# A change to a kernel

A Trainium2 kernel in Tile. Each change is traced through the code before it is run; then its result is given, and at the end why.

## The inputs

From the reference program:

~~~python
D_MODEL = 1024
BATCH = 1
SEQ = 1024
DEPTH = 2
CTX_LEN = 256
GRID_W = 64
N_MIXERS = 4
MLP_HIDDEN = 4 * D_MODEL
N_MOD = 6
NORM_EPS = 1e-6
NEG_INF = -1e30
ATTN_HEADS = 16
ATTN_KV_HEADS = 4
ATTN_GROUP = ATTN_HEADS // ATTN_KV_HEADS
HEAD_DIM = D_MODEL // ATTN_HEADS
WINDOW = 128
ATTN_BLOCK = 128
ROPE_BASE = 10000.0
ROPE_AXIS_DIM = HEAD_DIM // 2
ROPE_FREQS = ROPE_AXIS_DIM // 2
GLA_HEADS = 4
GLA_KEY_DIM = D_MODEL // 2
GLA_VAL_DIM = D_MODEL
GLA_DK = GLA_KEY_DIM // GLA_HEADS
GLA_DV = GLA_VAL_DIM // GLA_HEADS
GLA_GATE_RANK = 16
GLA_TAU = 16.0
SCAN_CHUNK = 64
RWKV_HEAD_SIZE = 64
RWKV_HEADS = D_MODEL // RWKV_HEAD_SIZE
RWKV_DECAY_RANK = 64
RWKV_AAA_RANK = 64
RWKV_GATE_RANK = 128
RWKV_LN_EPS = 64e-5
L2_EPS = 1e-12
HGRN_EXPAND = 128
HGRN_HEADS = D_MODEL // HGRN_EXPAND
HGRN_FORGET_DIM = HGRN_HEADS * HGRN_EXPAND
HGRN_IN_DIM = D_MODEL // HGRN_HEADS
N_ATTN_LAYERS = (DEPTH + 3) // N_MIXERS
N_GLA_LAYERS = (DEPTH + 2) // N_MIXERS
~~~

The reference program's inputs, by name, type and shape:

~~~text
x: float32 [1, 1024, 1024]
c: float32 [1, 1024]
ctx: float32 [1, 256, 1024]
c_ctx: float32 [1024]
w_mod: float32 [2, 1024, 6144]
b_mod: float32 [2, 6144]
g_pre_mix: float32 [2, 1024]
g_post_mix: float32 [2, 1024]
g_pre_mlp: float32 [2, 1024]
g_post_mlp: float32 [2, 1024]
w_mlp_in: float32 [2, 1024, 4096]
w_mlp_out: float32 [2, 4096, 1024]
attn_w_qkv: float32 [1, 1024, 1536]
attn_w_o: float32 [1, 1024, 1024]
attn_sink: float32 [1, 16]
gla_w_in: float32 [1, 1024, 3072]
gla_w_gate_down: float32 [1, 2, 1024, 16]
gla_w_gate_up: float32 [1, 2, 16, 512]
gla_gate_bias: float32 [1, 2, 512]
gla_g_norm: float32 [1, 256]
gla_w_o: float32 [1, 1024, 1024]
rwkv_mix: float32 [0, 6, 1024]
rwkv_w_rkv: float32 [0, 3, 1024, 1024]
rwkv_w0: float32 [0, 2, 1024]
rwkv_w_down: float32 [0, 2, 1024, 64]
rwkv_w_up: float32 [0, 2, 64, 1024]
rwkv_a0: float32 [0, 2, 1024]
rwkv_a_down: float32 [0, 2, 1024, 64]
rwkv_a_up: float32 [0, 2, 64, 1024]
rwkv_g_down: float32 [0, 1024, 128]
rwkv_g_up: float32 [0, 128, 1024]
rwkv_k_k: float32 [0, 1024]
rwkv_k_a: float32 [0, 1024]
rwkv_r_k: float32 [0, 16, 64]
rwkv_ln_w: float32 [0, 1024]
rwkv_ln_b: float32 [0, 1024]
rwkv_w_o: float32 [0, 1024, 1024]
hgrn_w_in: float32 [0, 1024, 3072]
hgrn_w_f: float32 [0, 2, 1024, 1024]
hgrn_lb: float32 [2, 1024]
hgrn_g_norm: float32 [0, 128]
hgrn_w_o: float32 [0, 1024, 1024]
~~~

## The kernel

This version passes the check below. Parts that the changes do not touch are left out, as marked.

~~~python
import math
from contextlib import ExitStack
import numpy as np
import concourse.bass as bass
import concourse.tile as tile
from concourse import mybir
from concourse.masks import make_identity
F32 = mybir.dt.float32
F32R = mybir.dt.float32r
AF = mybir.ActivationFunctionType
ALU = mybir.AluOpType
PSUM = bass.MemoryType.PSUM
DRAM = bass.MemoryType.DRAM
P = 128
D = 1024
KT = D // P
SEQ = 1024
CTX = 256
NC_T = CTX // P
NL_T = SEQ // P
NT = NC_T + NL_T
HID = 4096
HEADS = 16
KVH = 4
HD = 64
GRID_W = 64
EPS = 1e-6
BIG = 1e30
GH = 4
DK = 128
DV = 256
RANK = 16
TAU = 16.0
SLOTS = 45
LAG_T = 3
LAG_O = 4
class Acts:
    def __init__(self, kb, groups):
        self.kb, self.groups = kb, groups
        self.at = {i: (g, n) for g, grp in enumerate(groups) for n, i in enumerate(grp)}
        self.slots = [None] * len(groups)
    def alloc(self, g):
        if self.slots[g] is None:
            w = P * len(self.groups[g])
            per = 1024 // w
            self.slots[g] = [
                [self.kb.u((P, per, w), F32R, f"a{part}") for _ in range(KT // per)] for part in "hl"
            ]
        return self.slots[g]
    def pieces(self, i):
        g, n = self.at[i]
        sl = self.alloc(g)
        per = KT // len(sl[0])
        ts = slice(P * n, P * (n + 1))
        return [(per * j, per * (j + 1), sl[0][j][:, :, ts], sl[1][j][:, :, ts]) for j in range(len(sl[0]))]
    def group(self, g, k):
        sl = self.slots[g]
        per = KT // len(sl[0])
        return tuple(sl[part][k // per][:, k % per, :] for part in range(2))
    def tile(self, i, k):
        g, n = self.at[i]
        return tuple(a[:, P * n : P * (n + 1)] for a in self.group(g, k))
class Weights:
    def __init__(self, one):
        self.one, self.got = one, []
    def load(self, n=1):
        for _ in range(min(n, KT - len(self.got))):
            self.got.append(self.one(len(self.got)))
    def __getitem__(self, k):
        self.load(k + 1 - len(self.got))
        return self.got[k]
class Backbone:
    def __init__(self, es, tc, t, out):
        self.tc, self.nc, self.t, self.out = tc, tc.nc, t, out
        self.n = 0
        self.cp = es.enter_context(tc.tile_pool(name="cp", bufs=1))
        self.sm = es.enter_context(tc.tile_pool(name="sm", bufs=4))
        self.up = es.enter_context(tc.tile_pool(name="up", bufs=SLOTS))
        self.hp = es.enter_context(tc.tile_pool(name="hp", bufs=6))
        self.pp = es.enter_context(tc.tile_pool(name="pp", bufs=1, space=PSUM))
        self.dp = es.enter_context(tc.tile_pool(name="dp", bufs=1, space=DRAM))
    def nm(self, s):
        self.n += 1
        return f"{s}_{self.n}"
    def u(self, shape=(P, 1024), dt=F32, s="u"):
        free = int(np.prod(shape[1:]))
        tl = self.up.tile([P, 1024], dt, tag="u", name=self.nm(s))
        if len(shape) == 3:
            return tl[:, :free].rearrange("p (a b) -> p a b", a=shape[1])
        return tl[:, :free]
    def half(self, s="h", dt=F32):
        return self.hp.tile([P, 512], dt, tag="half", name=self.nm(s))
    def small(self, w, s="sm"):
        return self.sm.tile([P, w], F32, tag=f"s{w}", name=self.nm(s), bufs=12 if w == 2 else 6)
    def const(self, shape, s, dt=F32, tag=None):
        return self.cp.tile(list(shape), dt, tag=tag or s, name=s)
    def ps2(self, s="s"):
        return self.pp.tile([P, 1024], F32, tag="s", name=self.nm(s), bufs=2)
    def ps1(self, s="b"):
        return self.pp.tile([P, 512], F32, tag="b", name=self.nm(s), bufs=4)
    def split(self, src, hi, lo):
        self.nc.scalar.copy(hi, src)
        self.nc.vector.tensor_tensor(lo, src, hi.bitcast(F32), op=ALU.subtract)
    def weight(self, srcs, s="w"):
        raw = self.u(s=s + "r")
        for sl, ap in srcs:
            dst = raw[sl] if not callable(sl) else sl(raw)
            self.nc.sync.dma_start(dst, ap)
        hi, lo = self.u(dt=F32R, s=s + "h"), self.u(dt=F32R, s=s + "l")
        self.split(raw, hi, lo)
        return hi, lo
    def mm3(self, out, a, b, start, stop):
        mm = self.nc.tensor.matmul
        mm(out, a[0], b[0], start=start, stop=False)
        mm(out, a[0], b[1], start=False, stop=False)
        mm(out, a[1], b[0], start=False, stop=stop)
    def rms(self, x, junk):
        ss = self.small(1, "ss")
        self.nc.scalar.activation(junk, x, AF.Square, accum_out=ss)
        return self.rstd(ss, 1, 1.0 / D)
    def rstd(self, ss, w, inv_n):
        nc = self.nc
        r = self.small(w, "rs")
        nc.gpsimd.tensor_scalar(r, ss, inv_n, EPS, ALU.mult, ALU.add)
        nc.gpsimd.tensor_tensor(r, r, self.mhalf[:, :w], op=ALU.pow)
        return r
    def consts(self):
# ... lines 128 to 132 left out
        nc.gpsimd.memset(self.mhalf, -0.5)
        crow = self.half("crow")[:16, :P]
        nc.sync.dma_start(crow[0:8, :], t["c"].rearrange("o (k p) -> (o k) p", p=P))
        nc.sync.dma_start(crow[8:16, :], t["c_ctx"].rearrange("(k p) -> k p", p=P))
        self.xs = [self.x_in(0), self.x_in(1)]
        rows = self.half("rows")[:40, :P]
        nc.sync.dma_start(rows[0:16, :], t["g_pre_mix"].rearrange("l (k p) -> (l k) p", p=P))
        brows = self.half("brows")[:96, :P]
        nc.sync.dma_start(brows, t["b_mod"].rearrange("l (k p) -> (l k) p", p=P))
        nc.sync.dma_start(rows[16:32, :], t["g_pre_mlp"].rearrange("l (k p) -> (l k) p", p=P))
        nc.sync.dma_start(rows[32:40, :], t["gla_gate_bias"].rearrange("o d (k p) -> (o d k) p", p=P))
        sg = self.half("sg")[:16, :P]
        nc.scalar.activation(sg, crow, AF.Exp, scale=-1.0)
        nc.vector.tensor_scalar(sg, sg, 1.0, None, ALU.add)
        nc.vector.reciprocal(sg, sg)
        nc.vector.tensor_mul(crow, crow, sg)
        pc = self.ps1()
        nc.tensor.transpose(pc[:, 0:16], crow, self.ident[:16, :16])
        nc.tensor.transpose(pc[:, 16:56], rows, self.ident[:40, :40])
        nc.tensor.transpose(pc[:, 56:152], brows, self.ident[:96, :96])
        self.cT = self.const([P, 2 * KT + 30], "cT")
        nc.gpsimd.memset(self.cT, 0.0)
        nc.vector.tensor_copy(
            self.cT[:, : 2 * KT].rearrange("p (k s) -> p k s", s=2), pc[:, 0:16].rearrange("p (s k) -> p k s", s=2)
        )
        self.cols = self.const([P, 40], "cols")
        nc.vector.tensor_copy(self.cols, pc[:, 16:56])
        self.bcol = self.const([P, 2, 48], "bcol")
        nc.vector.tensor_copy(self.bcol, pc[:, 56:152].rearrange("p (l c) -> p l c", l=2))
    def mod_start(self, l, g):
        nc, t = self.nc, self.t
        st = {"l": l, "g": g, "k": 0, "ps": self.ps1("mod")}
        if g:
            j0, key = ((0, "g_post_mix"), (2, "g_post_mlp"))[g - 1]
            for n, src in (("brow", t["b_mod"][l : l + 1, 2048 * g + 512 * j0 :]), ("gp", t[key][l : l + 1])):
                rows = self.half(n)
                nc.gpsimd.memset(rows, 0.0)
                for j in range(2):
                    r = 32 * (j0 + j)
                    one = src[:, 512 * j : 512 * (j + 1)]
                    nc.sync.dma_start(rows[r : r + 2, :], one.rearrange("o n -> (o n)").partition_broadcast(2))
                st[n] = rows
        return st
    def mod_step(self, st):
        nc = self.nc
        k, g, l = st["k"], st["g"], st["l"]
        wm = []
        for h in range(2):
            raw = self.u(s="wm")
            c0 = 2048 * g + 1024 * h
            nc.sync.dma_start(raw, self.t["w_mod"][l, P * k : P * (k + 1), c0 : c0 + 1024])
            wm.append(raw)
        for j in range(4):
            nc.tensor.matmul(
                st["ps"][32 * j : 32 * (j + 1), :],
                self.cT[:, 2 * k : 2 * k + 32],
                wm[j // 2][:, 512 * (j % 2) : 512 * (j % 2 + 1)],
                start=(k == 0),
                stop=(k == KT - 1),
                tile_position=(0, 32 * j),
            )
        st["k"] += 1
        if st["k"] == KT:
            self.mod_end(st)
    def mod_end(self, st):
        nc, t = self.nc, self.t
        l, g = st["l"], st["g"]
        m = self.half("mod")
        nc.scalar.copy(m, st["ps"])
        pc = self.ps1("modT")
        for c in range(4):
            nc.tensor.transpose(pc[:, P * c : P * (c + 1)], m[:, P * c : P * (c + 1)], self.ident)
        mt = self.const([P, 4, 4, 2], f"mt{l}{g}")
        bias = self.bcol[:, l, 16 * g : 16 * (g + 1)].rearrange("p (j c) -> p j c", j=4)
        nc.vector.tensor_tensor(
            mt, pc.rearrange("p (c j s) -> p j c s", c=4, j=4)[:, :, :, 0:2],
            bias.unsqueeze(3).to_broadcast([P, 4, 4, 2]), op=ALU.add,
        )
        self.mt[l, g] = mt
        if g:
            gm = self.const([P, 512], f"gm{g}")
            nc.gpsimd.tensor_tensor(gm, m, st["brow"], op=ALU.add)
            nc.gpsimd.tensor_tensor(gm, gm, st["gp"], op=ALU.mult)
            self.gm[l, g] = gm
        if g == 0:
            self.pre[l, 0] = self.modcols(l, 0, mt[:, 0:2], mt[:, 2:4])
        if g == 2:
            self.pre[l, 1] = self.modcols(l, 1, self.mt[l, 1][:, 2:4], mt[:, 0:2])
    def mod_first(self):
        nc = self.nc
        G, S = (self.const([P, 2, KT], f"{n}00") for n in "GS")
# ... lines 224 to 226 left out
        w = self.t["w_mod"][0].rearrange("(k p) n -> p k n", p=P)
        def load(c):
            wm = [self.u((P, KT, P), s="wm") for _ in range(2)]
            for j in range(2):
                nc.sync.dma_start(wm[j], w[:, :, D * j + P * c : D * j + P * (c + 1)])
            return wm
        def step(c, wm):
            ps = self.ps1("mod")
            for k in range(KT):
                for j in range(2):
                    nc.tensor.matmul(
                        ps[32 * j : 32 * (j + 1), :P], self.cT[:, 2 * k : 2 * k + 32], wm[j][:, k, :],
                        start=(k == 0), stop=(k == KT - 1), tile_position=(0, 32 * j),
                    )
            m = self.half("mod")[:64, :P]
            nc.scalar.copy(m, ps[:64, :P])
            return m
        def turn(c, m):
            pc = self.ps1("modT")[:, :64]
            nc.tensor.transpose(pc, m, self.ident[:64, :64])
            nc.vector.tensor_scalar(G[:, :, c], pc[:, 32:34], b1[:, c : c + 1], self.cols[:, c : c + 1], ALU.add, ALU.mult)
            nc.vector.tensor_scalar(S[:, :, c], pc[:, 0:2], self.bcol[:, 0, c : c + 1], None, ALU.add)
        return load, step, turn
    def modcols(self, l, which, shift, scale):
        nc = self.nc
        G = self.const([P, 2, KT], f"G{l}{which}")
        S = self.const([P, 2, KT], f"S{l}{which}")
        c0 = 16 * which + 8 * l
        gcol = self.cols[:, c0 : c0 + 8]
        for s in range(2):
            sc = scale.rearrange("p j c s -> p s (j c)")[:, s, :]
            nc.vector.scalar_tensor_tensor(G[:, s, :], sc, 1.0, gcol, ALU.add, ALU.mult)
            nc.vector.tensor_copy(S[:, s, :], shift.rearrange("p j c s -> p s (j c)")[:, s, :])
        return G, S
    def gate_rows(self, l, which, s):
        nc = self.nc
        gm = self.gm[l, 1 + which]
        row = self.u(s="grow")
        for j in range(2):
            r = 32 * (2 * which + j) + s
            pb = self.ps1("grow")
            nc.tensor.matmul(pb, self.ident[:, r : r + 1].to_broadcast([P, P]), gm, start=True, stop=True)
            nc.scalar.copy(row[:, 512 * j : 512 * (j + 1)], pb)
        return row
    def normed(self, x, junk=None):
        nc = self.nc
        xn = self.u(s="xn") if junk is None else x
        if junk is not None:
            x3 = x.rearrange("p (a b) -> p a b", a=junk.shape[1])
        r = self.rms(x, xn) if junk is None else self.rms(x3, junk)
        nc.vector.tensor_scalar(xn, x, r, None, ALU.mult)
        return xn
    def modulated(self, xn, l, which, s, dst):
        nc = self.nc
        G, S = self.pre[l, which]
# ... lines 282 to 299 left out
    def post_norm(self, y, x, grow):
        nc = self.nc
        r = self.rms(y, self.junk)
        o = self.u(s="xo")
        nc.vector.tensor_tensor(o, y, grow, op=ALU.mult)
        nc.vector.scalar_tensor_tensor(o, o, r, x, ALU.mult, ALU.add)
        return o
    def x_in(self, i):
        t = self.t
        x = self.u(s="x")
        src = t["ctx"][0, P * i : P * (i + 1), :] if i < NC_T else t["x"][0, P * (i - NC_T) : P * (i - NC_T + 1), :]
        self.nc.sync.dma_start(x, src)
        return x
    def attn_consts(self):
        nc, t = self.nc, self.t
        self.rope = self.const([P, 768], "rope")[:, :512].rearrange("p (c t f) -> p c t f", c=2, t=NL_T)
# ... lines 316 to 323 left out
        self.mask = self.const([P, 768], "mask")
# ... lines 325 to 333 left out
    def qkv_weights(self, k):
        w = self.t["attn_w_qkv"][0]
        self.wq.append(self.weight([(slice(None), w[P * k : P * (k + 1), 0:1024])], "wq"))
        if k % 2 == 0:
            src = w[P * k : P * (k + 2), 1024:1536].rearrange("(a p) n -> p a n", p=P)
            hi, lo = self.weight([(lambda r: r.rearrange("p (a n) -> p a n", a=2), src)], "wkv")
            for a in range(2):
                self.wkv.append((hi[:, 512 * a : 512 * (a + 1)], lo[:, 512 * a : 512 * (a + 1)]))
    def qkv_mm(self, h, i, k, pq, pkv):
        a, wq = h.tile(i, k), self.wq[k]
        for n in range(2):
            sl = slice(512 * n, 512 * (n + 1))
            self.mm3(pq[:, sl], a, (wq[0][:, sl], wq[1][:, sl]), k == 0, k == KT - 1)
        self.mm3(pkv, a, self.wkv[k], k == 0, k == KT - 1)
    def first_tiles(self, xs, h, pre):
        nc = self.nc
        load, step, turn = self.mod_first()
        self.wq, self.wkv = [], []
        wm = [load(0)]
        xT = [self.u((P, 4, 2 * P), s="xT") for _ in range(2)]
        junk = h.alloc(0)[0][0]
        xn = [self.normed(xs.pop(0), junk) for _ in range(2)]
        for i in range(2):
            for q in range(2):
                pt = self.ps1("xt")
                for k in range(4):
                    kk = 4 * q + k
                    nc.tensor.transpose(pt[:, P * k : P * (k + 1)], xn[i][:, P * kk : P * (kk + 1)], self.ident)
                nc.scalar.copy(xT[q][:, :, P * i : P * (i + 1)], pt.rearrange("p (k t) -> p k t", k=4))
        pq, pkv = [self.ps2("q") for _ in range(2)], [self.ps1("kv") for _ in range(2)]
        G, S = self.pre[0, 0]
        def operand(k):
            t = self.half("h")[:, : 2 * P]
            nc.vector.tensor_scalar(t, xT[k // 4][:, k % 4, :], G[:, 1, k : k + 1], S[:, 1, k : k + 1], ALU.mult, ALU.add)
            self.split(t, *h.group(0, k))
        m = step(0, wm[0])
        self.qkv_weights(0)
        wm.append(load(1))
        turn(0, m)
        operand(0)
        for k in range(KT):
            if k + 1 < KT:
                m = step(k + 1, wm[k + 1])
                self.qkv_weights(k + 1)
            if k + 2 < KT:
                wm.append(load(k + 2))
            self.qkv_mm(h, 0, k, pq[0], pkv[0])
            if k + 1 < KT:
                turn(k + 1, m)
                operand(k + 1)
            else:
                nxt = pre(2)
            if k == KT - 3:
                xs += [self.x_in(2), self.x_in(3)]
            self.qkv_mm(h, 1, k, pq[1], pkv[1])
        return pq, pkv, nxt
    def qkv_tile(self, i, h):
        pq, pkv = self.ps2("q"), self.ps1("kv")
        for k in range(KT):
            self.qkv_mm(h, i, k, pq, pkv)
        self.qkv_out(i, pq, pkv)
    def qkv_out(self, i, pq, pkv):
        nc = self.nc
        q = self.u(s="q")
        nc.scalar.activation(q, pq, AF.Copy, scale=-(HD**-0.5))
        if i % 2 == 0:
            self.kv[i // 2] = self.u((P, 2, 512), s="kv")
        kv = self.kv[i // 2][:, i % 2, :]
        nc.scalar.copy(kv, pkv)
        self.q[i] = q
    def rotary(self, i):
        if i >= NC_T:
            self.rotate(self.kv[i // 2][:, i % 2, 0:256], 4, i - NC_T)
            self.rotate(self.q[i], 16, i - NC_T)
    def keys(self, i):
        nc = self.nc
        st = {}
        def double():
            st["two"] = self.half("k2")
            src = self.kv[i // 2][:, i % 2, 0:256].rearrange("p (g d) -> p g d", g=KVH)
            two = st["two"].rearrange("p (g c d) -> p g c d", g=KVH, c=2)
            for c in range(2):
                nc.gpsimd.tensor_scalar(two[:, :, c, :], src, 1.0, 0.0, ALU.mult, ALU.add)
        def turn():
            pt = self.ps1("kt")
            for g in range(KVH):
                nc.tensor.transpose(pt[:, P * g : P * (g + 1)], st["two"][:, P * g : P * (g + 1)], self.ident)
            st["kt"] = self.half("kt")
            nc.scalar.copy(st["kt"], pt)
        def apart(g0, g1):
            kt = st["kt"].rearrange("p (g t) -> p g t", g=KVH)[:, g0:g1, :]
            for part in range(2):
                if i < NC_T:
                    dst = [self.kc[p][:, g0:g1, P * i : P * (i + 1)] for p in range(2)]
                    pairs = [(kt, dst[part], dst[0])]
                else:
                    ts = slice(P * (i - NC_T), P * (i - NC_T + 1))
                    pairs = [
                        (kt[:, g - g0, :], self.kl[part][g][:, ts], self.kl[0][g][:, ts]) for g in range(g0, g1)
                    ]
                for src, to, hi in pairs:
                    if part == 0:
                        nc.scalar.copy(to, src)
                    else:
                        nc.gpsimd.tensor_tensor(to, src, hi.bitcast(F32), op=ALU.subtract)
        return [double, turn, lambda: apart(0, 2), lambda: apart(2, 4)]
    def queries(self, qs, i, g):
        nc = self.nc
        st = {}
        halves = (slice(0, 64), slice(64, 128))
        def turn():
            pt = self.ps1("qt")
            for c in range(4):
                j = 4 * g + c
                nc.tensor.transpose(pt[:, P * c : P * (c + 1)], self.q[i][:, P * j : P * (j + 1)], self.ident)
            st["pt"] = pt.rearrange("p (c t) -> p c t", c=4)
            qs[i, g] = self.u((P, 8, P), F32R, s="qs")
            st["q2"] = qs[i, g].rearrange("p (c b) t -> p c b t", b=2)
            for b in range(2):
                nc.scalar.copy(st["q2"][halves[b], :, b, :], st["pt"][halves[b]])
        def low(b):
            q2 = st["q2"]
            nc.vector.tensor_tensor(
                q2[halves[1 - b], :, b, :], st["pt"][halves[b]], q2[halves[b], :, b, :].bitcast(F32), op=ALU.subtract
            )
        return [turn, lambda: low(0), lambda: low(1)]
    def rotate(self, x, nh, b):
        nc = self.nc
        w = 32 * nh
        def half(ap, i):
            v = ap.rearrange("p (g two f) -> p g two f", two=2, f=16)[:, :, i, :]
            return v.rearrange("p (h a) f -> p h a f", a=2)
        def tab(c):
            v = self.rope[:, c, b, :].rearrange("p (a f) -> p a f", a=2)
            return v.unsqueeze(1).to_broadcast([P, nh, 2, 16])
        def tmp(tt):
            return tt.rearrange("p (h a f) -> p h a f", a=2, f=16)
        x1, x2 = half(x, 0), half(x, 1)
        t3 = self.half("t3")[:, :w]
        nc.gpsimd.tensor_tensor(tmp(t3), x1, tab(1), op=ALU.mult)
        t1, t2 = self.half("t1")[:, :w], self.half("t2")[:, :w]
        nc.vector.tensor_tensor(tmp(t1), x1, tab(0), op=ALU.mult)
        nc.vector.tensor_tensor(tmp(t2), x2, tab(1), op=ALU.mult)
        nc.gpsimd.tensor_tensor(x2, x2, tab(0), op=ALU.mult)
        nc.vector.tensor_tensor(x1, tmp(t1), tmp(t2), op=ALU.subtract)
        nc.gpsimd.tensor_tensor(x2, x2, tmp(t3), op=ALU.add)
    def block(self, i):
        if i < NC_T:
            return 0, 0, CTX, self.mask[:, 384:640], list(range(NC_T))
        b = i - NC_T
        k0, k1 = max(b - 1, 0), min(b + 2, NL_T)
        nloc = P * (k1 - k0)
        if b == NL_T - 1:
            mask = self.mask.rearrange("p (a k) -> p a k", a=2)[:, :, 0:256]
        else:
            mask = self.mask[:, 384 - nloc : 640]
        return k0, k1, nloc + CTX, mask, [NC_T + k for k in range(k0, k1)] + list(range(NC_T))
    def scores(self, i, p, i4, qs):
        nc = self.nc
        k0, k1, w, mask, _ = self.block(i)
        off = 768 - w
        ps = [self.ps2("sc") for _ in range(2)]
        for e in range(2):
            g = 2 * p + e
            lhsT = qs[:, 4 * e + i4, :]
            for part in range(2):
                if k1 > k0:
                    rhs = self.kl[part][g][:, P * k0 : P * k1]
                    nc.tensor.matmul(ps[e][:, off:512], lhsT, rhs, start=(part == 0), stop=(part == 1))
            for part in range(2):
                rhs = self.kc[part][:, g, :]
                nc.tensor.matmul(ps[e][:, 512:768], lhsT, rhs, start=(part == 0), stop=(part == 1))
        def like(ap):
            return ap if len(mask.shape) == 2 else ap.rearrange("p (a k) -> p a k", a=2)
        c0 = 8 * p + 2 * i4
        nm, sums, den = self.small(2, "nm"), self.small(2, "sum"), self.small(2, "den")
        probs = []
        st = {"probs": probs, "nm": nm, "sums": sums, "den": den, "c0": c0}
        for e in range(2):
            pr = self.u(s="pr")[:, :w]
            nc.vector.tensor_tensor_reduce(
                out=like(pr), in0=like(ps[e][:, off:768]), in1=mask, scale=1.0,
                scalar=self.nsink[:, c0 + e : c0 + e + 1],
                op0=ALU.add, op1=ALU.min, accum_out=nm[:, e : e + 1],
            )
            nc.scalar.activation(pr, pr, AF.Exp, bias=nm[:, e : e + 1], scale=-1.0, accum_out=sums[:, e : e + 1])
            probs.append(pr)
        nc.gpsimd.tensor_tensor(den, nm, self.nsink[:, c0 : c0 + 2], op=ALU.subtract)
        nc.scalar.activation(den, den, AF.Exp)
        nc.gpsimd.tensor_tensor(den, den, sums, op=ALU.add)
        return st
    def divided(self, st):
        nc = self.nc
        den, probs = st["den"], st["probs"]
        nc.vector.reciprocal(den, den)
        for e in range(2):
            nc.gpsimd.tensor_scalar(probs[e], probs[e], den[:, e : e + 1], 0.0, ALU.mult, ALU.add)
    def turned(self, i, probs):
        nc = self.nc
        n = len(self.block(i)[4])
        if n == 2:
            parts = [[(e, kt) for e in range(2) for kt in range(2)]]
        else:
            parts = [[(e, kt) for kt in range(4)] for e in range(2)] + [[(e, 4) for e in range(2)]] * (n - 4)
        dst = self.u((P, 2, 512), s="pT")
        res = {}
        for c, part in enumerate(parts):
            pt = self.ps1("pt")
            w = P * len(part)
            for j, (e, kt) in enumerate(part):
                nc.tensor.transpose(pt[:, P * j : P * (j + 1)], probs[e][:, P * kt : P * (kt + 1)], self.ident)
            pT = dst[:, c, :] if c < 2 else self.half("pT")[:, :w]
            if c == 0:
                nc.vector.tensor_copy(pT, pt[:, :w])
            else:
                nc.scalar.copy(pT, pt[:, :w])
            for j, at in enumerate(part):
                res[at] = pT[:, P * j : P * (j + 1)]
        return res
    def values(self, i, p, i4, pT):
        nc = self.nc
        ktiles = self.block(i)[4]
        if i4 == 0:
            self.po[i, p] = self.ps1("o")
        po = self.po[i, p]
        for n, tile_i in enumerate(ktiles):
            for e in range(2):
                g = 2 * p + e
                nc.tensor.matmul(
                    po[64 * e : 64 * (e + 1), P * i4 : P * (i4 + 1)],
                    self.kv[tile_i // 2][:, tile_i % 2, 256 + HD * g : 256 + HD * (g + 1)],
                    pT[e, n],
                    start=(n == 0),
                    stop=(n == len(ktiles) - 1),
                )
        if i4 == 3:
            if p == 0:
                self.oT[i] = self.u((P, 8, P), s="oT")
            nc.scalar.copy(self.oT[i][:, 4 * p : 4 * (p + 1), :], po.rearrange("p (a b) -> p a b", a=4))
    def attention(self, steps, weights, o_ready):
        self.kl = [[self.u(dt=F32R, s="kl") for _ in range(KVH)] for _ in range(2)]
        pairs = [(i, p, i4) for i in range(NT) for p in range(2) for i4 in range(4)]
        qs, probs, pT = self.qs, {}, {}
        for f in self.keys(NC_T):
            f()
        side = []
        for t in range(len(pairs) + LAG_O):
            if t < len(pairs):
                i, p, i4 = pairs[t]
                probs[t] = self.scores(i, p, i4, qs[i, p])
            if 1 <= t <= len(pairs):
                self.divided(probs[t - 1])
            if t >= LAG_T and t - LAG_T < len(pairs):
                pT[t - LAG_T] = self.turned(pairs[t - LAG_T][0], probs.pop(t - LAG_T)["probs"])
            if t >= LAG_O:
                self.values(*pairs[t - LAG_O], pT.pop(t - LAG_O))
            if t < len(pairs) and i4 == 0:
                nxt = (i, 1) if p == 0 else (i + 1, 0)
                q = self.queries(qs, *nxt) if nxt[0] < NT else []
                key = i + 2 if i >= NC_T else NC_T + 1
                k = self.keys(key) if (p == 1 if i >= NC_T else i == 1 and p == 1) and key < NT else []
                side = [k[0:1], q[0:1] + k[1:2], q[1:2] + k[2:3], q[2:3] + k[3:4]]
            for f in side.pop(0) if side else ():
                f()
            if steps and t >= 1:
                steps.pop(0)()
            if t >= len(pairs) - 20 and t % 4 == 0 or t >= len(pairs):
                weights.load()
            if t == len(pairs) - 1:
                o_ready()
    def o_weights_attn(self):
        w = self.t["attn_w_o"][0].rearrange("(p b i d) n -> p i b d n", p=2, b=2, i=4)
        return Weights(
            lambda k: self.weight([(slice(64 * e, 64 * (e + 1)), w[k // 4, k % 4, e]) for e in range(2)], "wo")
        )
    def out_proj(self, o, wo, between):
        py = self.ps2("y")
        for k in range(KT):
            for n in range(2):
                sl = slice(512 * n, 512 * (n + 1))
                self.mm3(py[:, sl], (o[0][:, k, :], o[1][:, k, :]), (wo[k][0][:, sl], wo[k][1][:, sl]), k == 0, k == KT - 1)
            if k == KT // 2 - 1:
                between()
        return py
    def mlp_in(self, l, n):
        src = self.t["w_mlp_in"][l][:, P * n : P * (n + 1)].rearrange("(k p) n -> p k n", p=P)
        return self.weight([(lambda r: r.rearrange("p (k n) -> p k n", k=KT), src)], "wi")
    def mlp(self, l, h, hooks, finish, nxt, rest, tail=2, halved=None):
        nc = self.nc
        w_out = self.t["w_mlp_out"][l]
# ... lines 624 to 626 left out
        def load_out(n):
            return self.weight([(slice(None), w_out[P * n : P * (n + 1), :])], "wu")
        def hidden(wi, a, gi):
            nw = P * len(groups[gi])
            ph = self.ps1("ph")
            for k in range(KT):
                wk = (wi[0][:, P * k : P * (k + 1)], wi[1][:, P * k : P * (k + 1)])
                self.mm3(ph[:, :nw], wk, h.group(gi, k), k == 0, k == KT - 1)
            r = self.half("relu")[:, :nw]
            nc.scalar.activation(r, ph[:, :nw], AF.Relu)
            nc.gpsimd.tensor_tensor(r, r, r, op=ALU.mult)
            self.split(r, *(part[:, a % 2, :nw] for part in hid[gi][a // 2]))
        acc, ahead = {}, []
        for b, units in enumerate(blocks):
# ... lines 641 to 646 left out
            ]
            wo = []
            if b == 0:
                wi = nxt
                for gi in range(len(groups)):
                    for a in range(2):
                        if gi == len(groups) - 1:
                            ahead.append(self.mlp_in(l, 2 + a))
                        if gi == 0:
                            wo.append(load_out(a))
                        hidden(wi[a], a, gi)
                        if rest and (a == 0 or len(groups) == 2):
# ... lines 659 to 696 left out
    def gla_consts(self):
# ... lines 698 to 708 left out
        self.after = self.const([P, P], "after", mybir.dt.int32)
# ... lines 710 to 716 left out
        self.ogd = [self.dp.tile([P, D], F32, name=f"ogd{i}") for i in range(NL_T)]
        self.gk, self.gq, self.gkc, self.gv = {}, {}, {}, {}
    def gla_col_weights(self, c0):
        w = self.t["gla_w_in"][0]
        res = []
        for q in range(4):
            src = w[256 * q : 256 * (q + 1), c0 : c0 + 512].rearrange("(a p) n -> p a n", p=P)
            hi, lo = self.weight([(lambda r: r.rearrange("p (a n) -> p a n", a=2), src)], "wg")
            for a in range(2):
                res.append((hi[:, 512 * a : 512 * (a + 1)], lo[:, 512 * a : 512 * (a + 1)]))
        return res
    def gla_head_weights(self, c0):
        src = self.t["gla_w_in"][0][:, c0 : c0 + P].rearrange("(k p) n -> p k n", p=P)
        hi, lo = self.weight([(lambda r: r.rearrange("p (k n) -> p k n", k=KT), src)], "wh")
        return [(hi[:, P * k : P * (k + 1)], lo[:, P * k : P * (k + 1)]) for k in range(KT)]
    def rows_proj(self, h, i, w):
        pv = self.ps1("rp")
        for k in range(KT):
            self.mm3(pv, h.tile(i, k), w[k], k == 0, k == KT - 1)
        return pv
    def gla_v(self, h, i, w, hp):
        if i % 2 == 0:
            self.gv[hp, i // 2] = self.u((P, 2, 512), s="gv")
        self.nc.scalar.copy(self.gv[hp, i // 2][:, i % 2, :], self.rows_proj(h, i, w))
    def gla_og(self, h, i, w, n):
        nc = self.nc
        og, px = self.half("og"), self.rows_proj(h, i, w)
        nc.scalar.activation(og, px, AF.Exp, scale=-1.0)
        nc.scalar.activation(og, og, AF.Ln, bias=1.0)
        nc.scalar.activation(og, og, AF.Exp, scale=-1.0)
        nc.vector.tensor_tensor(og, og, px, op=ALU.mult)
        og3 = og.rearrange("p (a v) -> p a v", a=2)
        nc.gpsimd.tensor_tensor(og3, og3, self.gnorm.unsqueeze(1).to_broadcast([P, 2, DV]), op=ALU.mult)
        nc.sync.dma_start(self.ogd[i - NC_T][:, 512 * n : 512 * (n + 1)], og)
# ... lines 751 to 785 left out
    def chunks(g):
        return slice(0, 2) if g == 0 else slice(4 * g - 2, 4 * g + 2)
# ... lines 788 to 806 left out
    def gla_running(self, head, g, logs):
# ... lines 808 to 836 left out
        return res
    def gla_head(self, h, head, wk, wq, ex, last, between):
        nc = self.nc
        if head % 2 == 0:
# ... lines 841 to 877 left out
        nc.scalar.activation(fac, fac, AF.Exp, scale=1.0 / TAU)
        return ex
    def kchunk(self, head, d, i):
        if i < NC_T:
            return self.gkc[head // 2][:, 2 * (head % 2) + d, P * i : P * (i + 1)]
        return self.lat_chunk(self.gk[head], d, i)
    @staticmethod
    def lat_chunk(pair, d, i):
        g, n = divmod(i - NC_T, 4)
        return pair[g][:, d, P * n : P * (n + 1)]
    def gla_turn(self, hp, d, i):
        nc = self.nc
        pt = self.ps1("kT")
        for e in range(2):
            nc.tensor.transpose(pt[:, P * e : P * (e + 1)], self.kchunk(2 * hp + e, d, i), self.ident)
        kt = self.half("kt")[:, : 2 * P]
        nc.scalar.copy(kt, pt[:, : 2 * P])
        return kt
# ... lines 896 to 911 left out
    def gla_scaled(self, hp, d, prev, q, r):
        for e in range(2):
            sl = slice(DV * e, DV * (e + 1))
            fac = self.fac[2 * hp + e][:, d, prev : prev + 1]
            self.nc.gpsimd.tensor_scalar(r[:, sl], q[:, sl], fac, 0.0, ALU.mult, ALU.add)
# ... lines 917 to 949 left out
    def gla_forward(self, hp, back):
# ... lines 951 to 953 left out
        for i in range(NT):
# ... lines 955 to 962 left out
            if i >= NC_T:
# ... lines 964 to 971 left out
                yield i, po
            kt, am = nxt, nam
    def gla_out(self, i, o0, o1):
        nc = self.nc
        sg = self.u(s="sg")
        nc.sync.dma_start(sg, self.ogd[i - NC_T])
        on = self.u(s="on")
        ss = self.small(4, "ss4")
        for hd in range(GH):
            src = (o0, o1)[hd // 2][:, DV * (hd % 2) : DV * (hd % 2 + 1)]
            sl = slice(DV * hd, DV * (hd + 1))
            nc.scalar.activation(on[:, sl], src, AF.Square, accum_out=ss[:, hd : hd + 1])
        r = self.rstd(ss, 4, 1.0 / DV)
        for hd in range(GH):
            src = (o0, o1)[hd // 2][:, DV * (hd % 2) : DV * (hd % 2 + 1)]
            sl = slice(DV * hd, DV * (hd + 1))
            nc.vector.scalar_tensor_tensor(on[:, sl], src, r[:, hd : hd + 1], sg[:, sl], ALU.mult, ALU.mult)
        return on
    def turn(self, on):
        hi, lo = self.u((P, KT, P), F32R, "oh"), self.u((P, KT, P), F32R, "ol")
        for g in range(2):
            pt = self.ps1("oT")
            for k in range(4):
                kk = 4 * g + k
                self.nc.tensor.transpose(pt[:, P * k : P * (k + 1)], on[:, P * kk : P * (kk + 1)], self.ident)
            sl = slice(4 * g, 4 * (g + 1))
            self.split(pt.rearrange("p (a b) -> p a b", a=4), hi[:, sl, :], lo[:, sl, :])
        return hi, lo
    def stream(self, i):
        return 1 if i < NC_T else 0
    def run(self):
# ... lines 1003 to 1009 left out
        def pre(i):
            h = Acts(self, [[i]])
            dst = h.pieces(i)
            xn = self.normed(xs.pop(0), dst[0][2])
            self.modulated(xn, 0, 0, self.stream(i), dst)
            if i + 2 < NT:
                xs.append(self.x_in(i + 2))
            return h
        with self.tc.manual_schedule():
            self.consts()
            xs = self.xs
            pq, pkv, h = self.first_tiles(xs, h, pre)
        self.attn_consts()
        for i in range(2):
            self.qkv_out(i, pq[i], pkv[i])
        st = [self.mod_start(0, 1)]
        for i in range(2, NT):
            nxt = pre(i + 1) if i + 1 < NT else None
            if i == NT - 2:
                self.kc = [self.u((P, KVH, CTX), F32R, s="kc") for _ in range(2)]
                self.qs = {}
                for f in self.keys(0) + self.keys(1) + self.queries(self.qs, 0, 0):
                    f()
            self.qkv_tile(i, h)
            h = nxt
            if i < NT - 2:
                self.rotary(i)
            for _ in range(2 if i > 2 else 0):
                if st[-1]["k"] == KT and len(st) < 2:
                    st.append(self.mod_start(0, 2))
                if st[-1]["k"] < KT:
                    self.mod_step(st[-1])
        wo = self.o_weights_attn()
        steps = [lambda: self.mod_step(st[-1])] * (KT - st[-1]["k"])
        steps += [lambda: self.rotary(NT - 2), lambda: self.rotary(NT - 1)]
        ready = {}
        def o_ready():
            ready["rows"] = [self.gate_rows(0, 0, s) for s in range(2)]
            ready["o"] = parts(0)
            ready["x"] = self.x_in(0)
        def parts(i):
            hi, lo = self.u((P, KT, P), F32R, "oh"), self.u((P, KT, P), F32R, "ol")
            self.split(self.oT[i], hi, lo)
            return hi, lo
        self.attention(steps, wo, o_ready)
        rows = ready["rows"]
        later = self.const([P, 768], "later", tag="rope")
        self.gnorm, self.junk = later[:, :DV], later[:, DV:].bitcast(mybir.dt.bfloat16)
        x1d = [self.dp.tile([P, D], F32, name=f"x1d{i}") for i in range(NT)]
        h1 = Acts(self, groups)
        def mixing(tiles, parts, wo, x_of, row_of, keep, h, l, o, x, last):
            tiles = list(tiles)
            n = len(tiles)
            o, x, y, xn = {0: o}, {0: x}, {}, {}
            def residual(s):
                i = tiles[s]
                x1 = self.post_norm(y.pop(s), x.pop(s), row_of(i))
                nc.gpsimd.dma_start(keep(i), x1)
                xn[s] = x1
            def onward(s):
                i = tiles[s]
                self.modulated(xn.pop(s), l, 1, self.stream(i), h.pieces(i))
            def normed(s):
                xn[s] = self.normed(xn[s])
            for s in range(n):
                if s + 1 < n:
                    o[s + 1] = parts(tiles[s + 1])
                    x[s + 1] = x_of(tiles[s + 1])
                def between():
                    if s >= 1:
                        residual(s - 1)
                    if s >= 2:
                        onward(s - 2)
                    if s >= 1:
                        normed(s - 1)
                y[s] = self.out_proj(o.pop(s), wo, between)
                if s == n - 1:
                    last()
            residual(n - 1)
            return [lambda: (onward(n - 2), normed(n - 1)), lambda: onward(n - 1)]
        first = {}
        def mlp_ready():
            first["wi"] = [self.mlp_in(0, n) for n in range(2)]
        rest = mixing(
            range(NT), parts, wo, self.x_in, lambda i: rows[self.stream(i)], lambda i: x1d[i], h1, 0,
            ready["o"], ready["x"], mlp_ready,
        )
        mods = []
        def mod_next():
            if not mods or mods[-1]["k"] == KT:
                mods.append(self.mod_start(1, len(mods)))
            self.mod_step(mods[-1])
        def gla_first():
            first["rows"] = [self.gate_rows(0, 1, s) for s in range(2)]
            first["wv"] = self.gla_col_weights(1024)
        hooks = [[mod_next] * (2 if b < 9 else 1) for b in range(15)] + [[gla_first]]
        x2d = [self.dp.tile([P, D], F32, name=f"x2d{i}") for i in range(NL_T)]
        h2 = Acts(self, groups)
        x1, xn = {}, {}
        def load_x1(i):
            x1[i] = self.u(s="x1")
            nc.sync.dma_start(x1[i], x1d[i])
# ... lines 1112 to 1127 left out
                nc.gpsimd.tensor_tensor(y, y, first["rows"][self.stream(i)], op=ALU.mult)
# ... lines 1129 to 1142 left out
        ready = {}
        def weights(head):
            return self.gla_head_weights(P * 4 + P * head), self.gla_head_weights(P * head)
        def heads_ready(n, hp):
            if n == 4:
                ready["w"] = weights(2 * hp)
            if n == 6:
                ready["ex"] = self.gla_running(2 * hp, 0, self.gla_gates(2 * hp, 0))
        def heads(hp):
            ex, w = ready["ex"], ready["w"]
            for head in range(2 * hp, 2 * hp + 2):
                nxt = []
                def between():
                    if head % 2 == 0:
                        nxt.extend(weights(head + 1))
                ex = self.gla_head(h2, head, *w, ex, head % 2, between)
                w = nxt
# ... lines 1160 to 1181 left out
        wo = Weights(lambda k: self.weight([(slice(None), w[P * k : P * (k + 1), :])], "wo"))
        back = self.gla_backward(1)
        on = {}
# ... lines 1185 to 1187 left out
        def mixed(i):
            return self.turn(on[i])
        row = self.gate_rows(1, 0, 0)
        x3d = [self.dp.tile([P, D], F32, name=f"x3d{i}") for i in range(NL_T)]
        h3 = Acts(self, lat_groups)
        def x2_in(i):
            x = self.u(s="x2")
            nc.sync.dma_start(x, x2d[i - NC_T])
            return x
        def mlp1_ready():
            first["wi"] = [self.mlp_in(1, n) for n in range(2)]
# ... lines 1199 to 1203 left out
        def last_rows():
            last["row"] = self.gate_rows(1, 1, 0)
            for i in lat:
                x = last["x"][i] = self.u(s="x3")
                nc.sync.dma_start(x, x3d[i - NC_T])
# ... lines 1209 to 1236 left out
        def output(i):
            o, r = ends.pop(i)
            nc.vector.scalar_tensor_tensor(o, o, r, last["x"][i], ALU.mult, ALU.add)
            nc.sync.dma_start(self.out[0, P * (i - NC_T) : P * (i - NC_T + 1), :], o)
        self.mlp(1, h3, [[] for _ in range(14)] + [[last_rows]], finish1, first["wi"], rest, 4, NT - 1)
def backbone(tc, t, out):
    with ExitStack() as es:
        Backbone(es, tc, t, out).run()
def rope_tables():
    f = np.arange(16, dtype=np.float32)
    inv = np.float32(10000.0) ** (-f * np.float32(2.0) / np.float32(32.0))
    pos = np.arange(SEQ)
    row, col = (pos // GRID_W).astype(np.float32), (pos % GRID_W).astype(np.float32)
    ang = np.concatenate([row[:, None] * inv, col[:, None] * inv], axis=1).astype(np.float32)
    tab = np.stack([np.cos(ang), np.sin(ang)]).astype(np.float32)
    return np.ascontiguousarray(tab.reshape(2, NL_T, P, 32).transpose(2, 0, 1, 3))
_INS = [
# ... lines 1254 to 1257 left out
def kernel(**inputs):
# ... lines 1259 to 1263 left out
    t = {
        n[3:]: nc.dram_tensor(n, a.shape, mybir.dt.from_np(a.dtype), kind="ExternalInput").ap()
        for n, a in arrays.items()
    }
    out = nc.dram_tensor("out_0", (1, SEQ, D), F32, kind="ExternalOutput").ap()
# ... lines 1269 to 1273 left out
~~~

## The check

Each version is built for the chip and then run in the instruction-level simulator with its race detector on. The run must end, and the outputs must be finite and agree with the reference within bounds. A version can fail by a data race, a semaphore race, a deadlock, NaN or inf, wrong values, a read of memory that it has not written, or a refusal by the build. The simulator fills memory that was never written with NaN and refuses most reads of bytes that still belong to an earlier tile. Tile gives a tile its slot at its first write; tiles of one tag take their slots in the order in which the code first writes them, while other ready work may be reordered; a deadlock over slots is found when the kernel is built.

## Change 1, to the kernel above

~~~diff
--- before.py
+++ after.py
@@ -32,6 +32,9 @@
 RANK = 16
 TAU = 16.0
 SLOTS = 45
+CTX0 = 4
+CPT = 3
+MODS = [0, 0, 0, 2, 2, 2, 2, 2, 2, 2]
 LAG_T = 3
 LAG_O = 4
 class Acts:
@@ -387,10 +390,11 @@
                 xs += [self.x_in(2), self.x_in(3)]
             self.qkv_mm(h, 1, k, pq[1], pkv[1])
         return pq, pkv, nxt
-    def qkv_tile(self, i, h):
+    def qkv_tile(self, i, h, between=lambda k: None):
         pq, pkv = self.ps2("q"), self.ps1("kv")
         for k in range(KT):
             self.qkv_mm(h, i, k, pq, pkv)
+            between(k)
         self.qkv_out(i, pq, pkv)
     def qkv_out(self, i, pq, pkv):
         nc = self.nc
@@ -491,28 +495,32 @@
     def scores(self, i, p, i4, qs):
         nc = self.nc
         k0, k1, w, mask, _ = self.block(i)
-        off = 768 - w
-        ps = [self.ps2("sc") for _ in range(2)]
+        if i < NC_T:
+            both = self.ps1("sc")
+            sc = [both[:, w * e : w * (e + 1)] for e in range(2)]
+        else:
+            sc = [self.ps2("sc")[:, 768 - w : 768] for _ in range(2)]
         for e in range(2):
             g = 2 * p + e
             lhsT = qs[:, 4 * e + i4, :]
             for part in range(2):
                 if k1 > k0:
                     rhs = self.kl[part][g][:, P * k0 : P * k1]
-                    nc.tensor.matmul(ps[e][:, off:512], lhsT, rhs, start=(part == 0), stop=(part == 1))
+                    nc.tensor.matmul(sc[e][:, : w - CTX], lhsT, rhs, start=(part == 0), stop=(part == 1))
             for part in range(2):
                 rhs = self.kc[part][:, g, :]
-                nc.tensor.matmul(ps[e][:, 512:768], lhsT, rhs, start=(part == 0), stop=(part == 1))
+                nc.tensor.matmul(sc[e][:, w - CTX :], lhsT, rhs, start=(part == 0), stop=(part == 1))
         def like(ap):
             return ap if len(mask.shape) == 2 else ap.rearrange("p (a k) -> p a k", a=2)
         c0 = 8 * p + 2 * i4
         nm, sums, den = self.small(2, "nm"), self.small(2, "sum"), self.small(2, "den")
         probs = []
         st = {"probs": probs, "nm": nm, "sums": sums, "den": den, "c0": c0}
+        both = self.half("pr") if i < NC_T else None
         for e in range(2):
-            pr = self.u(s="pr")[:, :w]
+            pr = self.u(s="pr")[:, :w] if i >= NC_T else both[:, w * e : w * (e + 1)]
             nc.vector.tensor_tensor_reduce(
-                out=like(pr), in0=like(ps[e][:, off:768]), in1=mask, scale=1.0,
+                out=like(pr), in0=like(sc[e]), in1=mask, scale=1.0,
                 scalar=self.nsink[:, c0 + e : c0 + e + 1],
                 op0=ALU.add, op1=ALU.min, accum_out=nm[:, e : e + 1],
             )
@@ -535,7 +543,7 @@
             parts = [[(e, kt) for e in range(2) for kt in range(2)]]
         else:
             parts = [[(e, kt) for kt in range(4)] for e in range(2)] + [[(e, 4) for e in range(2)]] * (n - 4)
-        dst = self.u((P, 2, 512), s="pT")
+        dst = self.u((P, 2, 512), s="pT") if n > 2 else self.half("pT").unsqueeze(1)
         res = {}
         for c, part in enumerate(parts):
             pt = self.ps1("pt")
@@ -570,37 +578,30 @@
             if p == 0:
                 self.oT[i] = self.u((P, 8, P), s="oT")
             nc.scalar.copy(self.oT[i][:, 4 * p : 4 * (p + 1), :], po.rearrange("p (a b) -> p a b", a=4))
-    def attention(self, steps, weights, o_ready):
-        self.kl = [[self.u(dt=F32R, s="kl") for _ in range(KVH)] for _ in range(2)]
-        pairs = [(i, p, i4) for i in range(NT) for p in range(2) for i4 in range(4)]
+    def attention(self, tiles, lags):
+        pairs = [(i, p, i4) for i in tiles for p in range(2) for i4 in range(4)]
         qs, probs, pT = self.qs, {}, {}
-        for f in self.keys(NC_T):
-            f()
         side = []
-        for t in range(len(pairs) + LAG_O):
+        lag_t, lag_o = lags
+        for t in range(len(pairs) + lag_o):
             if t < len(pairs):
                 i, p, i4 = pairs[t]
                 probs[t] = self.scores(i, p, i4, qs[i, p])
             if 1 <= t <= len(pairs):
                 self.divided(probs[t - 1])
-            if t >= LAG_T and t - LAG_T < len(pairs):
-                pT[t - LAG_T] = self.turned(pairs[t - LAG_T][0], probs.pop(t - LAG_T)["probs"])
-            if t >= LAG_O:
-                self.values(*pairs[t - LAG_O], pT.pop(t - LAG_O))
+            if t >= lag_t and t - lag_t < len(pairs):
+                pT[t - lag_t] = self.turned(pairs[t - lag_t][0], probs.pop(t - lag_t)["probs"])
+            if t >= lag_o:
+                self.values(*pairs[t - lag_o], pT.pop(t - lag_o))
             if t < len(pairs) and i4 == 0:
                 nxt = (i, 1) if p == 0 else (i + 1, 0)
-                q = self.queries(qs, *nxt) if nxt[0] < NT else []
-                key = i + 2 if i >= NC_T else NC_T + 1
-                k = self.keys(key) if (p == 1 if i >= NC_T else i == 1 and p == 1) and key < NT else []
+                q = self.queries(qs, *nxt) if nxt[0] in tiles else []
+                key = i + 2 if i >= NC_T else NT
+                k = self.keys(key) if p == 1 and key < NT else []
                 side = [k[0:1], q[0:1] + k[1:2], q[1:2] + k[2:3], q[2:3] + k[3:4]]
             for f in side.pop(0) if side else ():
                 f()
-            if steps and t >= 1:
-                steps.pop(0)()
-            if t >= len(pairs) - 20 and t % 4 == 0 or t >= len(pairs):
-                weights.load()
-            if t == len(pairs) - 1:
-                o_ready()
+            yield t
     def o_weights_attn(self):
         w = self.t["attn_w_o"][0].rearrange("(p b i d) n -> p i b d n", p=2, b=2, i=4)
         return Weights(
@@ -1023,25 +1024,43 @@
         for i in range(2):
             self.qkv_out(i, pq[i], pkv[i])
         st = [self.mod_start(0, 1)]
+        def mod_more():
+            if st[-1]["k"] == KT:
+                if len(st) == 2:
+                    return
+                st.append(self.mod_start(0, 2))
+            self.mod_step(st[-1])
+        def lat_first(k):
+            if k == 4:
+                self.kl = [[self.u(dt=F32R, s="kl") for _ in range(KVH)] for _ in range(2)]
+                for f in self.keys(NC_T) + self.keys(NC_T + 1) + self.queries(self.qs, NC_T, 0):
+                    f()
+        self.qs = {}
+        early = self.attention(range(NC_T), (1, 2))
         for i in range(2, NT):
             nxt = pre(i + 1) if i + 1 < NT else None
-            if i == NT - 2:
+            if i == CTX0:
                 self.kc = [self.u((P, KVH, CTX), F32R, s="kc") for _ in range(2)]
-                self.qs = {}
                 for f in self.keys(0) + self.keys(1) + self.queries(self.qs, 0, 0):
                     f()
-            self.qkv_tile(i, h)
+            if i < NT - 1:
+                self.qkv_tile(i, h)
+            else:
+                self.qkv_tile(i, h, lat_first)
             h = nxt
             if i < NT - 2:
                 self.rotary(i)
-            for _ in range(2 if i > 2 else 0):
-                if st[-1]["k"] == KT and len(st) < 2:
-                    st.append(self.mod_start(0, 2))
-                if st[-1]["k"] < KT:
-                    self.mod_step(st[-1])
+            for _ in range(MODS[i]):
+                mod_more()
+            if i >= CTX0:
+                for _ in range(CPT):
+                    next(early, None)
+        for _ in early:
+            pass
         wo = self.o_weights_attn()
-        steps = [lambda: self.mod_step(st[-1])] * (KT - st[-1]["k"])
-        steps += [lambda: self.rotary(NT - 2), lambda: self.rotary(NT - 1)]
+        more = 2 * KT - sum(s["k"] for s in st)
+        steps = {1: lambda: self.rotary(NT - 2), 2: lambda: self.rotary(NT - 1)}
+        steps |= {4 + 8 * n: mod_more for n in range(more)}
         ready = {}
         def o_ready():
             ready["rows"] = [self.gate_rows(0, 0, s) for s in range(2)]
@@ -1051,7 +1070,14 @@
             hi, lo = self.u((P, KT, P), F32R, "oh"), self.u((P, KT, P), F32R, "ol")
             self.split(self.oT[i], hi, lo)
             return hi, lo
-        self.attention(steps, wo, o_ready)
+        n = 8 * NL_T
+        for pair in self.attention(range(NC_T, NT), (LAG_T, LAG_O)):
+            if pair in steps:
+                steps[pair]()
+            if pair >= n - 20 and pair % 4 == 0 or pair >= n:
+                wo.load()
+            if pair == n - 1:
+                o_ready()
         rows = ready["rows"]
         later = self.const([P, 768], "later", tag="rope")
         self.gnorm, self.junk = later[:, :DV], later[:, DV:].bitcast(mybir.dt.bfloat16)
~~~

### Trace

1. Hunks in order.
- Constants: `CTX0 = 4`, `CPT = 3`, `MODS` (sum 14).
- `qkv_tile` gains `between(k)`, called while `pq` (tag "s") and `pkv` (tag "b") are accumulating.
- `scores`: context tiles put both heads in one `ps1` bank, and their probabilities in one "half" tile.
- `turned`: context `dst` becomes a "half" tile with `unsqueeze(1)`.
- `attention` becomes a generator over `tiles` with `lags`; `kl` allocation and `keys(NC_T)` leave it.
- `run`: `mod_more`, `lat_first`; context attention `early` is interleaved with QKV tiles 4 to 9, lags (1, 2); steps move to pairs 4, 12.
- The latent attention loop drives `steps`, `wo.load`, `o_ready`.

2. Context scores in one bank. w = 256: e=0 writes columns 0:256, e=1 writes 256:512. `k1 > k0` is false, so only `sc[e][:, 0:]`. Order: e0 start, e0 accumulate, e1 start, e1 accumulate. The second start clears the bank's bits after e0's group has closed; the Trainium skill, "PSUM — Partial Sum Buffer", states that only bits are cleared, not data, and that matmuls complete in program order. Both halves hold correct sums. For latent tiles `sc[e][:, : w - CTX]` is columns 768-w:512 and `[:, w - CTX :]` is 512:768, the earlier ranges.

3. Shapes in `turned`. n=2: one part of 4 transposes, w=512, `dst` is [128,1,512], `dst[:, 0, :]` is [128,512]. Latent tiles have n of 4 or 5 and keep the "u" tile.

4. Who writes keys and queries first? `early` runs lazily; the first `next` is at i=4, after `kc`, `keys(0)`, `keys(1)`, `queries(0,0)`. Side work: t=0 builds (0,1), t=4 builds (1,0), t=8 builds (1,1), each finished within 4 trips. At t=12, nxt=(2,0) is not in `range(2)`; `lat_first` builds it instead. `keys(2)`, `keys(3)`, `queries(2,0)` run at i=9, k=4, after `rotary(2)` and `rotary(3)`. In the latent loop `keys(i+2)` runs at p=1: `keys(8)` at pair 36, `keys(9)` at pair 44, after the rotaries at pairs 1 and 2. Tile i+1 needs key tile i+2, written one p-step earlier. Every read has its writer.

5. Modulation count. Group 1: steps at i=3,4,5,6, 8 in all. `mod_start(0, 2)` at i=7; k=2, 4, 6 after i=7,8,9. `more` = 16-14 = 2, at pairs 4 and 12. `gm[0,1]` exists long before `o_ready` at pair 63.

6. Trips of `early`: 16+2 = 18, three per tile: t0-2 at i=4, 3-5, 6-8, 9-11, 12-14, 15-17 at i=9. Exactly consumed.

7. Can tag "b" (4 slots) deadlock? Long holders: mod `ps`, `po`, `pkv`. During `early` trips: ps + po, leaving two for `sc`, `pt`, `qt`. With lag_o=2, `po` for pairs 0-3 lives t2 to t5. `queries.turn` at trip 1 of a group holds `qt` until `low(1)` at trip 3. At t=2: ps, qt(0,1), po, so one slot is free; `sc(2)` is freed by its two reduces, `pt` by its copy. Order in t=2: scores, turned, values (po first written), `low(0)`. Then i=5: `modulated` (lines left out), then `qkv_tile` takes `pkv`: ps, qt, po, pkv = 4, full but `pkv` is released by `qkv_out`. t=3 takes `sc` in that slot, then `pt`, then `low(1)` frees qt. No fifth holder appears there.

8. The boundary at i=6. Trips 3-5 at i=5: t5 closes po(0,0), and `queries(1,0).turn` takes qt at t5, held until t7. i=6: ps, qt, pkv. Then the 8th `mod_step` calls `mod_end`: `pc` taken while ps is released by `nc.scalar.copy(m, ...)`. Three at most. At i=7: t6-8 left po(0,1) open (t6 to t9), qt freed at t7. `mod_start` ps first written after QKV 7. t9: ps, po, then qt(1,1) at t9 until t11; t10: po(1,0) opens, po(0,1) closed at t9. ps, qt, po plus one transient: 4. At i=9: po(1,1) opens t14, closes t17. During `lat_first`: ps (group 2, k=4), po(1,1), pkv = 3 held. `keys.turn` uses the fourth and frees it by its copy, twice; `queries.turn` takes it and both lows follow at once. It fits. For `modulated`, at most three are held (ps, qt, po at i=5); its lines are left out, so its need for more than one at a time is not established.

9. Can tag "half" (6 slots) deadlock? Long holders: `brow` and `gp`, first written by `memset` in `mod_start`, released at `mod_end`. `early` at a trip end t: `pr(t)` live (turned at t+1), `pT(t-1)` live (values at t+1). Within trip t: pr(t), pr(t-1), pT(t-2), pT(t-1) = 4, plus 2 = 6 at most. `pT(t-1)` is written after the transposes that release pr(t-1), while pr(t), pT(t-2) are live: five, and it fits; `values` then frees pT(t-2).

10. Between tiles the holders are brow, gp, pr(t), pT(t-1) = 4, two free. After t2, i=5 runs `qkv_tile(5)`, then `self.rotary(5)`, since 5 < 8. `rotate` takes three: `t3` written first by GpSimd from x1; `t1`, then `t2` by VectorE. Releases: `t1` by `tensor_tensor(x1, tmp(t1), tmp(t2), subtract)`, which needs `t2`. `t3` by the last line, `x2 = x2 + t3`, which follows `x2 = x2 * tab(0)`, which must follow the read of x2 that writes `t2`. So t3, t1, t2 need three slots together, and 4+3 = 7 > 6.

11. Can a holder be released first by reordering? `pr(2)` is released by `turned` at t3 through transposes into a `ps1` tile `pt`; the write to `pT(2)` is not needed to release `pr(2)`, only the transposes are. These need `divided(probs[2])` (no new tile) and a "b" slot, taken in tag order: after pkv(5), the mod steps, `sc(3)`. `sc(3)` needs `qs[0,0]` only, and gets the slot of pkv. Then `pt` needs another slot: held are ps, qt, po, sc(3). `sc(3)` is released by reduces writing `pr(3)`, a half tile behind `t2`. qt is released by `low(1)`, which writes the existing `qs` tile and allocates nothing, so it may run early. That would free a slot for `pt`, and pr(2) would go.

12. The other holder: `pT(1)` is released by `values(1)` at t3, matmuls into the open `po`, reading `kv[0]` and `pT(1)`. No new tile is needed; it is ready work that Tile may move ahead of the stalled `t2`. This frees a slot, so `t2` is written. At i=6 (after t5): pT(4) needs a new `po` behind `sc(6)`, `pt`; held are ps or nothing, qt, sc(6), pt, so `pt` gets a slot and frees pr(5). `mod_end`'s `m` sits behind `t2`, keeping ps: ps, and then `pc` precedes `sc(6)` in tag order and its transposes need `m`. So `sc(6)` and `pt` sit behind `pc`, `pc` behind `m`, `m` behind `t2` of `rotary(6)`.

13. Close the cycle at i=6. Holders: brow, gp (released after `m`), pr(5) (needs `pt` at t6, behind `pc`), pT(4) (needs `po(0,1)` at t6, behind `pc`), t3, t1 (need `t2`). All six wait on `t2`, which needs a slot. Code order at i=6 is `rotary(6)`, two `mod_more` (k=7, 8), then t6, as step 5 and step 6 counted. No reordering opens it.

14. Weighing. PSUM flags, shapes and first writes close. The "half" shortage at i=5 resolves by reordering; the one at i=6 is a cycle on every schedule, given first writes in code order per tag. The forecast is a slot deadlock found at build; pressure on tag "u" at `lat_first` comes later and would be of the same kind.

Verdict before the run: it deadlocks (chance of passing: 7 in 100).

### Result

The version deadlocked.

~~~text
DeadlockException: Deadlock detected!
Tile tail_7091 (needed by I-7092, InstMemset from kernel.py::702) is waiting for a slot of tag 'mask' of pool 'cp' (bufs=1); all of that tag's slots are held by mask_670.
Tile later_6127 (needed by I-7102, InstDMACopy from kernel.py::714) is waiting for a slot of tag 'rope' of pool 'cp' (bufs=1); all of that tag's slots are held by rope_664.
Tile t2_284_1598 (needed by I-1600, InstTensorTensor from kernel.py::480) is waiting for a slot of tag 'half' of pool 'hp' (bufs=6); all of that tag's slots are held by brow_125_686, gp_126_690, pT_264_1462, pr_263_1451, t1_283_1597, t3_282_1595.
If the tiles on a line above must be live at the same time, raise bufs= for their tag or give some of them another tag.
  line 1295, in kernel: with tile.TileContext(nc, schedule_with_timeline_sim=True) as tc:
~~~

## Trying a fix

Step 13 found this fault. Counting names from brow_125 makes pr_263 and pT_264 the pr(5) and pT(4) held across `rotary(6)`; t3_282 and t1_283 await t2_284 in its first `rotate`. brow_125 and gp_126 idle until `mod_end`; loading them there supplies two slots and keeps the interleaving.

~~~diff
--- before.py
+++ after.py
@@ -164,17 +164,5 @@
         nc.vector.tensor_copy(self.bcol, pc[:, 56:152].rearrange("p (l c) -> p l c", l=2))
     def mod_start(self, l, g):
-        nc, t = self.nc, self.t
-        st = {"l": l, "g": g, "k": 0, "ps": self.ps1("mod")}
-        if g:
-            j0, key = ((0, "g_post_mix"), (2, "g_post_mlp"))[g - 1]
-            for n, src in (("brow", t["b_mod"][l : l + 1, 2048 * g + 512 * j0 :]), ("gp", t[key][l : l + 1])):
-                rows = self.half(n)
-                nc.gpsimd.memset(rows, 0.0)
-                for j in range(2):
-                    r = 32 * (j0 + j)
-                    one = src[:, 512 * j : 512 * (j + 1)]
-                    nc.sync.dma_start(rows[r : r + 2, :], one.rearrange("o n -> (o n)").partition_broadcast(2))
-                st[n] = rows
-        return st
+        return {"l": l, "g": g, "k": 0, "ps": self.ps1("mod")}
     def mod_step(self, st):
         nc = self.nc
@@ -214,4 +202,13 @@
         self.mt[l, g] = mt
         if g:
+            j0, key = ((0, "g_post_mix"), (2, "g_post_mlp"))[g - 1]
+            for n, src in (("brow", t["b_mod"][l : l + 1, 2048 * g + 512 * j0 :]), ("gp", t[key][l : l + 1])):
+                rows = self.half(n)
+                nc.gpsimd.memset(rows, 0.0)
+                for j in range(2):
+                    r = 32 * (j0 + j)
+                    one = src[:, 512 * j : 512 * (j + 1)]
+                    nc.sync.dma_start(rows[r : r + 2, :], one.rearrange("o n -> (o n)").partition_broadcast(2))
+                st[n] = rows
             gm = self.const([P, 512], f"gm{g}")
             nc.gpsimd.tensor_tensor(gm, m, st["brow"], op=ALU.add)
~~~

At `rotary(6)` the holders become pr(5), pT(4), t3, t1 and t2: five of six. In `mod_end` pr(5), pT(4), m, brow and gp also make five, and a trip alone needs at most four. No SBUF is added. Tag "u" appears to peak near 45, and at `lat_first` 14 weight slots are released for nine new tiles. The left-out lines of `modulated` and a hidden "u" or "b" shortage remain the main risks. Chance of passing: 77 in 100.

The patched version passed the check.

The pass confirms the slot shortage and its cure: with `brow` and `gp` taken in `mod_end`, five "half" tiles meet at `rotary(6)`. It does not prove the index: the name count guesses at left-out lines, four names per `modulated`. Given up is loading the two rows alongside the modulation steps. The same edit also covers the layer 1 groups, not tested alone; the patched version was not run on a chip.

## Why change 1 failed

The deciding rule comes from the check: tiles of one tag are first written in code order, so a holder whose release needs a later tile of the same tag, directly or through tiles of another tag that queue behind it, cannot make room for an earlier one. In the passing kernel no attention tile was live during these rotaries, so the two row tiles and the three of `rotate` made 2+3 = 5 of six. The 'mask' and 'rope' lines of the message are later tiles stalled behind the cycle.

On a chip. The build stops while the instructions are being ordered, so no program exists and nothing reaches a chip.

The trace in hindsight. Steps 10 and 13 decided it: 4+3 = 7 > 6.

Step 11, "`sc(3)` needs `qs[0,0]` only", is false: it also reads `self.kc`, already written. Step 12, "`pt` gets a slot and frees pr(5)", is false: `pt` queues behind `pc`, as the same step then corrects. Two slips change nothing: step 11 lists the mod steps in the "b" order, but at i=5 they first write no "b" tile, and step 8 puts the opening of `po(1,1)` at t14 under i=9, while t14 runs at the end of i=8, as step 6 counted.

The escape at i=5 (steps 11, 12) rests on reordering. The message prints no tile index; the name count likely places the stall at i=6, which agrees with that escape. Step 8 left `modulated` open. The patched version keeps the "b" use, the shared score bank and `lat_first`, so those doubts and the "u" pressure of step 14 are no fault under the check.

To carry over. When one loop's work is interleaved into another, or tiles move to a smaller tag, count at each multi-tile helper the tiles of that tag carried across plus those it needs together, against `bufs`. Then test whether each holder's release needs a tile written later in code order.
